# A change to a kernel

A Trainium2 kernel in raw Bass. Each change is traced through the code before it is run; then its result is given, and at the end why.

## The inputs

From the reference program:

~~~python
D_MODEL = 2048
BATCH = 1
SEQ = 512
DEPTH = 1
CHUNK = 64
WINDOW = 128
WINDOW_CHUNKS = WINDOW // CHUNK
ROPE_THETA = 10000.0
EPS = 1e-6
Q_BLOCK = 128
MASK_VALUE = -1e30
A_HEADS = 16
A_KV_HEADS = 2
A_HEAD_DIM = 64
A_WIDTH = A_HEADS * A_HEAD_DIM
B_HEADS = 8
B_Q_LORA = 512
B_KV_LORA = 256
B_NOPE = 128
B_ROPE = 64
B_V = 128
B_WIDTH = B_HEADS * B_V
MIX_WIDTH = A_WIDTH + B_WIDTH
A_Q_COLS = A_WIDTH
A_K_COLS = A_KV_HEADS * A_HEAD_DIM
A_V_COLS = A_KV_HEADS * A_HEAD_DIM
A_G_COLS = A_WIDTH
B_CQ_COLS = B_Q_LORA
B_CKV_COLS = B_KV_LORA
B_KR_COLS = B_ROPE
B_G_COLS = B_WIDTH
IN_COLS = A_Q_COLS + A_K_COLS + A_V_COLS + A_G_COLS + B_CQ_COLS + B_CKV_COLS + B_KR_COLS + B_G_COLS
kernel_name = "hybrid_swa_sink_mla_gated_block"
_drawn_inputs = setup_inputs
def setup_inputs(seed: int = 0) -> dict:
    key = jax.random.key(seed)
    ks = jax.random.split(key, 10)
    f32 = jnp.float32
    x = jax.random.normal(ks[0], (BATCH, SEQ, D_MODEL), f32)
    norm_in_w = 1.0 + 0.02 * jax.random.normal(ks[1], (D_MODEL,), f32)
    w_in = jax.random.normal(ks[2], (D_MODEL, IN_COLS), f32) * D_MODEL ** -0.5
    sinks_a = jax.random.normal(ks[3], (A_HEADS,), f32)
    q_a_norm_w = 1.0 + 0.02 * jax.random.normal(ks[4], (B_Q_LORA,), f32)
    w_q_b = jax.random.normal(ks[5], (B_Q_LORA, B_HEADS * (B_NOPE + B_ROPE)), f32) * B_Q_LORA ** -0.5
    kv_a_norm_w = 1.0 + 0.02 * jax.random.normal(ks[6], (B_KV_LORA,), f32)
    w_kv_b = jax.random.normal(ks[7], (B_KV_LORA, B_HEADS * (B_NOPE + B_V)), f32) * B_KV_LORA ** -0.5
    w_out = jax.random.normal(ks[8], (MIX_WIDTH, D_MODEL), f32) * MIX_WIDTH ** -0.5
    final_norm_w = 1.0 + 0.02 * jax.random.normal(ks[9], (D_MODEL,), f32)
    return {"x": x, "norm_in_w": norm_in_w, "w_in": w_in, "sinks_a": sinks_a,
            "q_a_norm_w": q_a_norm_w, "w_q_b": w_q_b, "kv_a_norm_w": kv_a_norm_w,
            "w_kv_b": w_kv_b, "w_out": w_out, "final_norm_w": final_norm_w}
def setup_inputs(seed=0):
    import zlib
    import numpy as np
    out = dict(_drawn_inputs(seed))
    spreads = {}
    factors = {'norm_in_w': 8.0,
     'sinks_a': 8.0,
     'q_a_norm_w': 8.0,
     'kv_a_norm_w': 8.0,
     'final_norm_w': 2.786}
    for name, (base, spread) in spreads.items():
        noise = np.random.default_rng([zlib.crc32(name.encode()), seed]).standard_normal(out[name].shape)
        drawn = base * np.exp(spread * noise) if base else spread * noise
        out[name] = __import__('jax').numpy.asarray(drawn.astype(out[name].dtype))
    for name, factor in factors.items():
        out[name] = (out[name] * factor).astype(out[name].dtype)
    return out
~~~

## The kernel

This version passes the check below. Parts that the changes do not touch are left out, as marked.

~~~python
from contextlib import ExitStack
import concourse.bass as bass
import numpy as np
from concourse import mybir
ALU = mybir.AluOpType
ACT = mybir.ActivationFunctionType
AX = mybir.AxisListType
F32 = mybir.dt.float32
F32R = mybir.dt.float32r
BF16 = mybir.dt.bfloat16
P = 128
D_MODEL, SEQ = 2048, 512
CHUNK = 64
EPS = 1e-6
MASK_VALUE = -1e30
A_HEADS, A_KV_HEADS, A_DIM = 16, 2, 64
B_HEADS, B_NOPE, B_ROPE, B_V = 8, 128, 64, 128
Q_LORA, KV_LORA = 512, 256
A_SCALE = A_DIM ** -0.5
B_SCALE = (B_NOPE + B_ROPE) ** -0.5
K_IN = D_MODEL // P
TOK = SEQ // P
A_TILES = A_HEADS * A_DIM // P
B_TILES = B_HEADS * B_V // P
MIX_TILES = A_TILES + B_TILES
CQ_T, CKV_T = Q_LORA // P, KV_LORA // P
CE = 1024
# ... lines 28 to 30 left out
KR_AT = 6
QA_LAST = 13
SPLIT_A_AT = QA0 + 14
# ... lines 34 to 37 left out
CHUNKS = WO0 + 32
RAW, HL = 2, 4
XS = 4
WARM = 14
AHEAD = 3
T_CQ, T_KR, T_QA, T_GT = 4, 8, 9, 17
T_PB = T_GT + 16
PAIRS = B_HEADS // 2
PB_TILES = 7
A_QUADS, A_CHUNKS = 4, SEQ // CHUNK
AT_SCORES = [{2: 0, 5: 1, 8: 2, 11: 3}] * 4
AT_TRANSPOSE = [{5: 0, 8: 1, 11: 2, 14: 3}] * 4
AT_PV = [{7: 0, 10: 1, 13: 2, 16: 3}] * 4
Q_SPLIT_AT, GATED_AT = 13, 1
LATENT_AT, LATENT_LOW_AT = {9: 0, 10: 1, 12: 2, 13: 3}, {10: (0,), 11: (1,), 13: (2, 3)}
B_STEPS = ("S0 F S1 L F T0 S2 F T1 S3 F T2 S4 F T3 S5 F S6 F V0 T4 S7 F T5 F T6 F T7 F").split()
B_PIECES = [((4, (0, 1)),), ((4, (2, 3)),), ((5, (0, 1)),), ((5, (2, 3)),), ((0, (0, 1)),), ((6, (0, 1)),), ((6, (2, 3)),),
            ((3, (0, 1)),), ((1, (0, 1)),), ((2, (0, 1)),), ()]
CHUNK_OF_TILE = (0, 2, 2, 0, 0, 1, 1)
TILE_ORDER = (4, 5, 0, 6, 3, 1, 2)
TILE_POS = {j: n for n, j in enumerate(TILE_ORDER)}
SPLIT = {j: n for n, j in enumerate(j for j in TILE_ORDER if j != 4)}
B_SPLITS, B_OWN_SPLITS = {4: 5, 5: 0, 6: 6, 8: 3}, [{0: (1,), 1: (2,)}, {0: (1,), 1: (2,)}, {0: (1,), 1: (2,)}, {0: (1, 2)}]
B_CHUNKS = [{2: (5,), 4: (6,), 10: (7,)}, {1: (8,), 3: (9,), 10: (10,)}, {1: (11,), 3: (12,), 10: (13,)},
            {1: (14,), 4: (15,), 6: (16,), 8: (17,), 10: (18,)}]
B_ROTARY = [{3: (0,), 4: (1, 2), 5: (3,), 6: (4,), 7: (5,)}] + [{2: (0,), 3: (1,), 4: (2, 3), 5: (4,), 6: (5,)}] * 3
B_ROTARY_FIRST, B_ROTARY_SECOND, B_ROTARY_HIGH = 8, 1, (0, 1, 1, 0)
B_TAKE = (9, 7, 7, 7)
T_BANK = (6, 6, 7, 6, 6, 6, 5, 6)
M_AT = {3: 2, 5: 3, 7: 4, 9: 5, 10: 6}
OUT_PIECES = [2, 1, 1, 1, 1, 1, 2, 2, 2, 1, 2]
def build(nc, w_stream, x_t, x_nat, gains, final_w, tables, out):
    with ExitStack() as ctx:
        def sem(name):
            return ctx.enter_context(nc.semaphore(name))
        def bank(name):
            return ctx.enter_context(nc.psum_tensor(name, [P, 512], F32))
        base = (nc.sbuf_base + 31) // 32 * 32
        place = [base]
        def at(name, shape, dt, offset):
            return nc.alloc_sbuf_tensor_at(name, shape, dt, offset=offset)
        def region(nbytes):
            start = place[0]
            place[0] += (nbytes + 31) // 32 * 32
            return start
# ... lines 83 to 85 left out
        KB = 1024
# ... lines 87 to 105 left out
        mask_b = at("mask_b", [P, SEQ], BF16, r_consts)
# ... lines 107 to 110 left out
        st_b = at("st_b", [P, 4, 4], F32, region(64))
# ... lines 112 to 114 left out
        r_rot = region(4096)
        cos_r = at("cos_r", [P, SEQ], F32, r_rot)
        sin_r = at("sin_r", [P, SEQ], F32, r_rot + 2048)
        gate_tmp = at("gate_tmp", [P, 2, SEQ], F32, r_rot)
        cos_b = [at("cos_b0", [P, SEQ], F32, r_x + 48 * KB), at("cos_b", [P, SEQ], F32, r_rot)]
        sin_b = [at("sin_b0", [P, SEQ], F32, r_x + 50 * KB), at("sin_b", [P, SEQ], F32, r_rot + 2048)]
        r_ckv = region(8192)
        ckv_hi = at("ckv_hi", [P, CKV_T, SEQ], F32R, r_ckv)
        ckv_lo = at("ckv_lo", [P, CKV_T, SEQ], F32R, r_ckv + 4096)
        fw = at("fw", [P, D_MODEL], F32, r_ckv)
        r_cq = region(8192)
        cq = at("cq", [P, CQ_T, SEQ], F32, r_cq)
        kr_hi = at("kr_hi", [P, SEQ], F32R, region(2048))
        kr_lo = at("kr_lo", [P, SEQ], F32R, region(2048))
        r_tmp = region(6144)
        t1 = at("t1", [P, SEQ], F32, r_tmp)
        t2 = at("t2", [P, SEQ], F32, r_tmp + 2048)
        t3 = at("t3", [P, SEQ], F32, r_tmp + 4096)
        t1_r, t2_r, t3_r = (at(f"t{n + 1}_r", [P, SEQ], F32R, r_tmp + 2048 * n) for n in range(3))
        r4 = region(36 * KB)
        xs = at("xs", [P, 2, CE], F32, r4)
        sq = at("sq", [P, 2, CE], F32, r4 + 8 * KB)
        sq_hi = at("sq_hi", [P, SEQ], F32R, r4 + 10 * KB)
        sq_lo = at("sq_lo", [P, SEQ], F32R, r4 + 12 * KB)
        acc = at("acc", [P, CE], F32, r4 + 16 * KB)
        ckv = at("ckv", [P, CKV_T, SEQ], F32, r4 + 20 * KB)
        v_t = at("v_t", [P, CHUNK + SEQ], F32, r4 + 24 * KB)
        qs = at("qs", [P, 2, A_CHUNKS, 2, CHUNK], F32R, r4)
        k_parts = at("k_parts", [P, 2, CHUNK + SEQ], F32R, r4 + 8 * KB)
        va = at("va", [P, A_CHUNKS, 2, A_DIM], F32R, r4 + 12 * KB + 512)
        pa = at("pa", [P, 2, 4, P], F32, r4 + 16 * KB + 512)
        o_low = at("o_low", [P, 2, 2, CHUNK], F32, r4 + 20 * KB + 512)
        pta_hi = at("pta_hi", [P, SEQ], F32R, r4 + 21 * KB + 512)
        pta_lo = at("pta_lo", [P, SEQ], F32R, r4 + 23 * KB + 512)
        k_dup = at("k_dup", [P, A_KV_HEADS, SEQ], F32, r4 + 26 * KB + 512)
        v_f = at("v_f", [P, A_CHUNKS, P], F32, r4 + 30 * KB + 512)
        qn_hi, qn_lo, kn_hi, kn_lo, qr, vb_hi, vb_lo = ([] for _ in range(7))
        for par, r in enumerate((r_x, r4)):
            for n, (kept, name) in enumerate(((qn_hi, "qn_hi"), (qn_lo, "qn_lo"), (kn_hi, "kn_hi"), (kn_lo, "kn_lo"), (qr, "qr"))):
                kept.append(at(f"{name}{par}", [P, 2, SEQ], F32R, r + 4 * KB * n))
            vb_hi.append(at(f"vb_hi{par}", [P, TOK, 2 * P], F32R, r + 20 * KB))
            vb_lo.append(at(f"vb_lo{par}", [P, TOK, 2 * P], F32R, r + 24 * KB))
        pb = at("pb", [P, 4, SEQ], F32, r4 + 28 * KB)
        m_at = [r_cq, r_x, r_x + 8 * KB, r_x + 16 * KB, r_x + 32 * KB, r_x + 40 * KB, r_x + 24 * KB, r_x + 48 * KB]
        mx_hi = [at(f"mx_hi{j}", [P, 2, SEQ], F32R, o) for j, o in enumerate(m_at)]
        mx_lo = [at(f"mx_lo{j}", [P, 2, SEQ], F32R, o + 4 * KB) for j, o in enumerate(m_at)]
        y = at("y", [P, TOK, D_MODEL], F32, r4)
        junk = at("junk", [P, SEQ], F32, r4 + 32 * KB)
        y_gained = at("y_gained", [P, SEQ], F32, r4 + 34 * KB)
        fin_t = at("fin_t", [P, 4], F32, region(16))
        HALF, BY_ACT = SEQ // 2, 896
        assert place[0] <= nc.sbuf_usable_end, place[0]
        xs_at = [xs[:, 0, :], xs[:, 1, :]] + [mixed[:, 2 * i:2 * i + 2, :].rearrange("p a b -> p (a b)") for i in range(2)]
        sq_at = [acc[:, :], sq[:, 0, :], sq[:, 1, :]] + [mixed[:, 2 * i:2 * i + 2, :].rearrange("p a b -> p (a b)") for i in range(2, 7)]
        B = [bank(f"bank{i}") for i in range(8)]
        def turned(w):
            u, n = w % 8, P * (w % 4 + 1)
            return B[T_BANK[u]][:, 0:n]
        w_landed = [sem(f"w_landed{i}") for i in range(RAW)]
        w_hi_ready, w_lo_ready, w_used = sem("w_hi_ready"), sem("w_lo_ready"), sem("w_used")
        x_landed = [sem(f"x_landed{i}") for i in range(XS)]
        x_first, x_hi_ready, x_lo_ready, x_squared, x_summed = sem("x_first"), sem("x_hi_ready"), sem("x_lo_ready"), sem("x_squared"), sem("x_summed")
        gains_landed, tables_landed, rot_landed = sem("gains_landed"), sem("tables_landed"), sem("rot_landed")
        fold_landed, kr_folded = sem("fold_landed"), sem("kr_folded")
        y0_landed, y_landed = sem("y0_landed"), sem("y_landed")
        consts_set = sem("consts_set")
        norm_hi, norm_sum, norm_total, norm_root, norm_recip = sem("norm_hi"), sem("norm_sum"), sem("norm_total"), sem("norm_root"), sem("norm_recip")
        proj_done, proj_evac, gate_evac = sem("proj_done"), sem("proj_evac"), sem("gate_evac")
        rotated, lat_scaled, lat_hi, lat_lo = sem("rotated"), sem("lat_scaled"), sem("lat_hi"), sem("lat_lo")
        v_turned, v_kept, squares = sem("v_turned"), sem("v_kept"), sem("squares")
        a_zeroed, a_q_hi, a_q_lo, a_kv_hi, a_kv_lo = sem("a_zeroed"), sem("a_q_hi"), sem("a_q_lo"), sem("a_kv_hi"), sem("a_kv_lo")
        a_scores, a_summed, a_max, a_shift, a_exp, a_recip, a_probs = sem("a_scores"), sem("a_summed"), sem("a_max"), sem("a_shift"), sem("a_exp"), sem("a_recip"), sem("a_probs")
        a_low = sem("a_low")
        a_turned, a_pt_hi, a_pt_lo, a_pv, a_out = sem("a_turned"), sem("a_pt_hi"), sem("a_pt_lo"), sem("a_pv"), sem("a_out")
        gate_silu, gated = sem("gate_silu"), sem("gated")
        cqs_split, b_hi, b_lo = sem("cqs_split"), sem("b_hi"), sem("b_lo")
        b_rot_evac, b_rot, b_rot_hi, b_rot_lo = sem("b_rot_evac"), sem("b_rot"), sem("b_rot_hi"), sem("b_rot_lo")
        b_mask, b_scores, b_max, b_exp, b_recip, b_probs = sem("b_mask"), sem("b_scores"), sem("b_max"), sem("b_exp"), sem("b_recip"), sem("b_probs")
        b_turned, b_pt_hi, b_pt_lo, b_pv, b_out = sem("b_turned"), sem("b_pt_hi"), sem("b_pt_lo"), sem("b_pv"), sem("b_out")
        m_hi, m_lo, m_lo_pool = sem("m_hi"), sem("m_lo"), sem("m_lo_pool")
        o_done, o_evac, o_squared, o_gained, o_sum, o_total, o_root = sem("o_done"), sem("o_evac"), sem("o_squared"), sem("o_gained"), sem("o_sum"), sem("o_total"), sem("o_root")
        o_recip, o_scaled, o_scaled_act, stored = sem("o_recip"), sem("o_scaled"), sem("o_scaled_act"), sem("stored")
        block = ctx.enter_context(nc.Block())
        @block.sync
        def _(sp):
            for j in range(8):
                if j >= RAW:
                    sp.wait_ge(w_lo_ready, j - 1)
                sp.dma_start(w_raw[:, j % RAW, :], w_stream[j, :, :]).then_inc(w_landed[j % RAW], 16)
                if j >= XS:
# ... lines 205 to 223 left out
        def _(pool):
            def low_part(c, s):
                pool.wait_ge(w_hi_ready, c + 1)
                pool.tensor_tensor(w_lo[:, s % HL, :], w_raw[:, s % RAW, :], w_hi[:, s % HL, :].bitcast(F32), ALU.subtract)\
                    .then_inc(w_lo_ready, 1)
            def b_tile_low(p, j):
                n, par = 6 * p + SPLIT[j], p % 2
                pool.wait_ge(b_hi, n + 1)
                src = b_tmp[:, n % 2, :]
                if j in (1, 2):
                    dst, hi = vb_lo[par][:, 2 * j - 2:2 * j, :], vb_hi[par][:, 2 * j - 2:2 * j, :]
                    src = src.rearrange("p (a b) -> p a b", a=2)
                else:
                    dst, hi = (kn_lo, kn_hi) if j in (0, 3) else (qn_lo, qn_hi)
                    dst, hi = dst[par][:, j in (3, 6), :], hi[par][:, j in (3, 6), :]
                pool.tensor_tensor(dst, src, hi.bitcast(F32), ALU.subtract).then_inc(b_lo, 1)
            def mixed_low(j):
                pool.wait_ge(m_hi, j + 1)
                if j == 6:
                    pool.wait_ge(b_lo, 6 * PAIRS)
                pool.tensor_tensor(mx_lo[j][:, :, :], mixed[:, 2 * j:2 * j + 2, :], mx_hi[j][:, :, :].bitcast(F32), ALU.subtract)\
                    .then_inc(m_lo_pool, 1)
# ... lines 246 to 292 left out
        def _(act):
            def high_part(c, s):
                act.wait_ge(w_landed[s % RAW], 8 * (c - s % RAW) + 16)
                if not isinstance(c, int) or c >= HL:
                    act.wait_ge(w_used, c - (HL - 1))
                act.activation(w_hi[:, s % HL, :], w_raw[:, s % RAW, :], ACT.Copy).then_inc(w_hi_ready, 1)
            def x_high(j):
                act.wait_ge(x_landed[j % XS], 16 * (j // XS + 1))
                for h in range(2):
                    k = 2 * j + h
                    ins = act.activation(x_hi[:, k, :], xs_at[j % XS][:, SEQ * h:SEQ * h + SEQ], ACT.Copy, scale=g_in[:, k:k + 1])
                    if k == 0:
                        ins.then_inc(x_first, 1)
                ins.then_inc(x_hi_ready, 1)
            def x_square(j):
                act.activation(sq_at[j], xs_at[j % XS], ACT.Square).then_inc(x_squared, 1)
            act.dma_start(gain[:, :], gains[:, :]).then_inc(gains_landed, 16)
            act.dma_start(ident[:, :], tables[:, 0:P]).then_inc(tables_landed, 16)
            def preload(func):
                act.activation(preloaded[:, :], eps[:, :], func)
# ... lines 313 to 324 left out
            def root(n, total, width):
                act.wait_ge(norm_total, n)
                act.wait_ge(consts_set, 1)
                act.activation(t2[:, :], total, ACT.Sqrt, bias=eps[:, :], scale=1.0 / width).then_inc(norm_root, 1)
            def a_split_k(t):
                act.wait_ge(a_scores, 4 * t)
                act.activation(k_parts[:, 0, CHUNK:], k_dup[:, t // 2, :], ACT.Copy).then_inc(a_kv_hi, 1)
            def a_split_v(t):
                act.wait_ge(a_pv, 4 * t + 1)
                g = t // 2
                act.activation(va[:, :, 0, :], v_f[:, :, 64 * g:64 * g + 64], ACT.Copy).then_inc(a_kv_hi, 1)
            def a_split_q(t):
                act.wait_ge(a_scores, 4 * t)
                for e in range(2):
                    h = slice(64 * e, 64 * e + 64)
                    act.activation(qs[h, :, :, e, :], mixed[h, 2 * t:2 * t + 2, :].rearrange("p m (c q) -> p m c q", q=CHUNK), ACT.Copy)\
                        .then_inc(a_q_hi, 1)
            for c in range(GT0):
# ... lines 343 to 362 left out
                if c == QA0 + 4:
# ... lines 364 to 366 left out
                    act.wait_ge(lat_scaled, 1)
                    act.activation(ckv_hi[:, :, :], ckv[:, :, :], ACT.Copy).then_inc(lat_hi, 1)
            def a_exps(t, u):
                slot = u % 2
                act.wait_ge(a_shift, A_QUADS * t + u + 1)
                st = st_a[:, slot, :, :]
                for k in range(4):
                    act.activation(B[4][:, P * k:P * k + P], pa[:, slot, k, :], ACT.Exp,
                                   bias=st[:, 1, k:k + 1], scale=A_SCALE, accum_out=st[:, 3, k:k + 1])
                act.activation(st[:, 4, :], st[:, 2, :], ACT.Exp).then_inc(a_exp, 1)
            def a_pt_high(t, u):
                act.wait_ge(a_turned, A_QUADS * t + u + 3)
                act.wait_ge(a_pv, A_QUADS * t + u + 1)
                act.activation(pta_hi[:, :], B[6][:, :], ACT.Copy).then_inc(a_pt_hi, 1)
            def a_low_halves(t, i):
                act.wait_ge(a_pv, A_QUADS * t + i + 2)
                by_head = B[7][:, :].rearrange("p (c m e q) -> p e m c q", c=2, m=2, e=2)
                act.activation(o_low[0:64, :, :, :], by_head[64:128, 0], ACT.Copy)
                act.activation(o_low[64:128, :, :, :], by_head[0:64, 1], ACT.Copy).then_inc(a_low, 1)
            for t in range(4):
                for hf in range(17):
# ... lines 388 to 401 left out
                    if hf in LATENT_AT and t == 3:
                        act.wait_ge(w_used, GT0 + 28)
                        k = LATENT_AT[hf]
                        act.activation(cqs_hi[:, k, :], cq[:, k, :], ACT.Copy).then_inc(cqs_split, 1)
                    if hf == 12 and t == 3:
                        act.wait_ge(w_used, GT0 + 30)
# ... lines 408 to 411 left out
                for ct in range(4):
                    act.wait_ge(gate_evac, 4 * t + (TOK + ct + 1))
                    dst = gate_tmp[:, ct, :] if ct < 2 else mixed[:, 2 * t + A_TILES + ct - 2, :]
                    act.activation(dst, dst, ACT.Silu).then_inc(gate_silu, 1)
            def b_rotary_high(p, h):
                own = slice(64 * h, 64 * h + 64)
                act.wait_ge(b_rot, p + 1)
                act.activation(qr[p % 2][own, h, :], t3[own, :], ACT.Copy, scale=B_SCALE).then_inc(b_rot_hi, 1)
            def b_tile_high(p, j):
                idx, n = PB_TILES * p + TILE_POS[j], 6 * p + SPLIT[j]
                par, bk = p % 2, B[idx % 4]
                scale = B_SCALE if j >= 5 else 1.0
                act.wait_ge(proj_done, T_PB + idx + 1)
                if p > 0:
                    act.wait_ge(b_lo, n - 1)
                    act.activation(b_tmp[:, n % 2, :], bk[:, :], ACT.Copy, scale=scale)
                if j in (1, 2):
                    dst, src = vb_hi[par][:, 2 * j - 2:2 * j, :], bk[:, :].rearrange("p (a b) -> p a b", a=2)
                else:
                    dst, src = {0: kn_hi, 3: kn_hi, 5: qn_hi, 6: qn_hi}[j][par][:, {0: 0, 3: 1, 5: 0, 6: 1}[j], :], bk[:, :]
                act.activation(dst, src, ACT.Copy, scale=scale).then_inc(b_hi, 1)
            def b_expo(w):
                u = w % 8
                n = P * (u % 4 + 1)
                act.wait_ge(b_max, w + 1)
                act.activation(B[4 + u % 2][:, 0:n], B[4 + u % 2][:, 0:n], ACT.Exp, bias=st_b[:, u % 4, 0:1], scale=-1.0,
                               accum_out=st_b[:, u % 4, 2:3]).then_inc(b_exp, 1)
            def b_pt_high(w):
                i = w % 4
                act.wait_ge(b_turned, w + 5)
                if i == 0:
                    act.wait_ge(b_pv, w // 4 + 1)
                act.activation(ptb_hi[:, 0:i + 1, P * i:P * i + P], turned(w).rearrange("p (a b) -> p a b", a=i + 1),
                               ACT.Copy).then_inc(b_pt_hi, 1)
            def mixed_high(j):
                if j == 0:
                    act.wait_ge(lat_lo, 2 + CQ_T)
                elif j < 3:
                    act.wait_ge(b_scores, 24)
                elif j == 3 or j == 6:
                    act.wait_ge(b_pv, 7)
# ... lines 453 to 456 left out
                if j >= 4:
                    act.wait_ge(b_out, 2 * (j - 4) + 3)
                act.activation(mx_hi[j][:, :, :], mixed[:, 2 * j:2 * j + 2, :], ACT.Copy).then_inc(m_hi, 1)
            act.wait_ge(w_used, PB0)
            b_tile_high(0, 5)
# ... lines 462 to 506 left out
            def out_squares(n):
                for t in range(TOK):
                    act.wait_ge(o_evac, 4 * n + (t + 5))
                    act.wait_ge(o_squared, 4 * n + (t + 1))
                    act.activation(junk[:, :], y[:, t, bass.ds(SEQ * n, SEQ)], ACT.Square, accum_out=sumsq[:, t, bass.ds(n, 1)]).then_inc(o_squared, 1)
# ... lines 512 to 523 left out
            for t in range(TOK - 1):
# ... lines 525 to 530 left out
                act.wait_ge(o_gained, 8 + t + 1)
                act.activation(y[:, t, 0:CE], y[:, t, 0:CE], ACT.Copy, scale=fin[:, t, 2:3]).then_inc(o_scaled_act, 1)
            act.wait_ge(o_evac, 12 + 3 + 5)
            act.wait_ge(o_squared, 12 + 3 + 1)
# ... lines 535 to 542 left out
            act.wait_ge(o_gained, 12)
            act.activation(y[:, 3, 0:BY_ACT], y[:, 3, 0:BY_ACT], ACT.Copy, scale=fin[:, 3, 2:3]).then_inc(o_scaled_act, 1)
            act.wait_ge(o_scaled_act, 4)
            act.dma_start(out[0, P * 3:, 0:BY_ACT], y[:, 3, 0:BY_ACT]).then_inc(stored, 16)
        @block.vector
        def _(dve):
# ... lines 549 to 558 left out
            def w_low(c):
                dve.wait_ge(w_hi_ready, c + 1)
                dve.tensor_tensor(w_lo[:, c % HL, :], w_raw[:, c % RAW, :], w_hi[:, c % HL, :].bitcast(F32), ALU.subtract).then_inc(w_lo_ready, 1)
            def x_sum(i):
                dve.wait_ge(x_squared, i + 1)
                if i >= 2:
                    dve.wait_ge(x_summed, i - 1)
                dve.tensor_tensor(acc[:, :], acc[:, :], sq_at[i], ALU.add).then_inc(x_summed, 1)
            for j in range(8):
                w_low(j)
# ... lines 569 to 583 left out
            def halves(total, hi, lo, n):
                dve.wait_ge(norm_hi, 2 * n - 1)
                dve.tensor_copy(hi[:, :], total).then_inc(norm_hi, 1)
                dve.wait_ge(norm_hi, 2 * n)
                return dve.tensor_tensor(lo[:, :], total, hi[:, :].bitcast(F32), ALU.subtract)
            dve.tensor_tensor(t1[:, :], acc[:, 0:SEQ], acc[:, SEQ:CE], ALU.add).then_inc(norm_hi, 1)
            halves(t1[:, :], t2_r, t3_r, 1).then_inc(norm_sum, 1)
            dve.wait_ge(norm_root, 1)
# ... lines 592 to 596 left out
            def rotate_terms(src, cos, sin, count, evac=proj_evac):
                dve.tensor_tensor(t1[:, :], src[:, :], cos[:, :], ALU.mult)
                for q in range(4):
                    o = q ^ 1
                    ins = dve.tensor_tensor(t2[32 * q:32 * q + 32, :], src[32 * o:32 * o + 32, :], sin[32 * q:32 * q + 32, :], ALU.mult)
                ins.then_inc(evac, 1)
                dve.wait_ge(evac, count)
# ... lines 604 to 649 left out
            dve.wait_ge(lat_scaled, 2)
            dve.tensor_tensor(t3[:, :], t1[:, :], t2[:, :], ALU.add).then_inc(norm_hi, 1)
            dve.wait_ge(fold_landed, 16)
            dve.wait_ge(norm_total, 3)
            dve.tensor_copy(fold_r[:, :], fold[:, :])
            halves(t3[:, :], t1_r, t2_r, 4).then_inc(rotated, 1)
            dve.wait_ge(kr_folded, 1)
            dve.tensor_copy(kr_hi[:, :], B[5][:, :]).then_inc(lat_hi, 1)
            dve.wait_ge(lat_hi, 2)
            dve.tensor_tensor(kr_lo[:, :], B[5][:, :], kr_hi[:, :].bitcast(F32), ALU.subtract).then_inc(lat_lo, 1)
            dve.wait_ge(norm_total, 3)
            dve.wait_ge(lat_lo, 1)
            dve.memset(k_parts[:, :, 0:CHUNK].bitcast(F32), 0.0).then_inc(a_zeroed, 1)
            dve.sem_inc(gate_evac, 4)
            def turn_queries(m):
                dve.wait_ge(proj_done, T_QA + 1 + m)
                dve.wait_ge(rotated, 2 + m)
                rotate_terms(B[m], cos_r, sin_r, T_QA + 1 + m)
                dve.tensor_tensor(mixed[:, m, :], t1[:, :], t2[:, :], ALU.add).then_inc(rotated, 1)
            def a_maxima(t, u):
                slot, n = u % 2, A_QUADS * t + u
# ... lines 671 to 685 left out
                dve.scalar_tensor_tensor(out=st[:, 1, :], in0=st[:, 0, :], scalar=-A_SCALE, op0=ALU.mult,
                                         in1=neg_sinks[:, of_quad], op1=ALU.min).then_inc(a_max, 1)
                dve.wait_ge(a_max, 2 * n + 2)
                dve.tensor_tensor(st[:, 2, :], st[:, 1, :], sinks[:, of_quad], ALU.add).then_inc(a_shift, 1)
            def a_normalise(t, u):
                slot, n = u % 2, A_QUADS * t + u
                st = st_a[:, slot, :, :]
                dve.wait_ge(a_exp, n + 1)
                dve.tensor_tensor(st[:, 5, :], st[:, 3, :], st[:, 4, :], ALU.add).then_inc(a_recip, 1)
                dve.wait_ge(a_recip, 2 * n + 1)
                dve.reciprocal(st[:, 5, :], st[:, 5, :]).then_inc(a_recip, 1)
                dve.wait_ge(a_recip, 2 * n + 2)
                dve.tensor_tensor(pa[:, slot, :, :], B[4][:, :].rearrange("p (a b) -> p a b", a=4), st[:, 5, :].unsqueeze(2).to_broadcast([P, 4, P]), ALU.mult)\
                    .then_inc(a_probs, 1)
            def a_pt_low(t, u):
                dve.wait_ge(a_pt_hi, A_QUADS * t + u + 1)
                dve.tensor_tensor(pta_lo[:, :], B[6][:, :], pta_hi[:, :].bitcast(F32), ALU.subtract).then_inc(a_pt_lo, 1)
            def a_take(t, i):
                dve.wait_ge(a_low, A_QUADS * t + i + 1)
                by_head = B[7][:, :].rearrange("p (c m e q) -> p e m c q", c=2, m=2, e=2)
                for e in range(2):
                    h = slice(64 * e, 64 * e + 64)
                    out_e = mixed[h, bass.ds(2 * t, 2), P * i:P * i + P].rearrange("p m (c q) -> p m c q", c=2)
                    ins = dve.tensor_tensor(out_e, by_head[h, e], o_low[h, :, :, :], ALU.add)
                ins.then_inc(a_out, 1)
            def a_split_k(t):
                dve.wait_ge(a_kv_hi, t + 1)
                dve.tensor_tensor(k_parts[:, 1, CHUNK:], k_dup[:, t // 2, :], k_parts[:, 0, CHUNK:].bitcast(F32), ALU.subtract).then_inc(a_kv_lo, 1)
            def a_split_v(t):
                dve.wait_ge(a_kv_hi, t + 2)
                g = t // 2
                dve.tensor_tensor(va[:, :, 1, :], v_f[:, :, 64 * g:64 * g + 64], va[:, :, 0, :].bitcast(F32), ALU.subtract)\
                    .then_inc(a_kv_lo, 1)
            def a_split_q(t):
                for e in range(2):
                    h, o = slice(64 * e, 64 * e + 64), slice(64 - 64 * e, 128 - 64 * e)
                    dve.wait_ge(a_q_hi, 2 * t + e + 1)
                    ins = dve.tensor_tensor(qs[o, :, :, e, :], mixed[h, 2 * t:2 * t + 2, :].rearrange("p m (c q) -> p m c q", q=CHUNK),
                                            qs[h, :, :, e, :].bitcast(F32), ALU.subtract)
                ins.then_inc(a_q_lo, 1)
            def gate(t):
                for ct in range(2):
                    dve.wait_ge(gate_silu, 4 * t + ct + 1)
                    dve.wait_ge(a_out, 4 * t + 5)
                    dve.tensor_tensor(mixed[:, 2 * t + ct, :], mixed[:, 2 * t + ct, :], gate_tmp[:, ct, :], ALU.mult).then_inc(gated, 1)
# ... lines 731 to 736 left out
            for t in range(4):
# ... lines 738 to 761 left out
                for ct in range(4):
# ... lines 763 to 765 left out
                    dst = gate_tmp[:, ct, :] if ct < 2 else mixed[:, 2 * t + A_TILES + ct - 2, :]
                    dve.tensor_tensor(dst, B[ct][:, :], rstd[:, :], ALU.mult).then_inc(gate_evac, 1)
                    if ct == 1:
                        a_take(t, AT_PV[t][16])
            def b_rotary(p, part):
                bk, own = B[(PB_TILES * p + TILE_POS[4]) % 4], min(p, 1)
                if part == 0:
                    dve.wait_ge(proj_done, T_PB + PB_TILES * p + TILE_POS[4] + 1)
                    dve.wait_ge(rot_landed, 32 * own + 32)
                    if p > 0:
                        dve.wait_ge(b_rot_lo, 2 * p)
                if part < 4:
                    o = part ^ 1
                    dve.tensor_tensor(t2[32 * part:32 * part + 32, :], bk[32 * o:32 * o + 32, :], sin_b[own][32 * part:32 * part + 32, :], ALU.mult)
                elif part == 4:
                    dve.tensor_tensor(t1[:, :], bk[:, :], cos_b[own][:, :], ALU.mult).then_inc(b_rot_evac, 1)
                else:
                    dve.wait_ge(b_rot_evac, p + 1)
                    dve.tensor_tensor(t3[:, :], t1[:, :], t2[:, :], ALU.add).then_inc(b_rot, 1)
            def b_tile_low(j):
                par, bk = 0, B[TILE_POS[j] % 4]
# ... lines 787 to 794 left out
                else:
                    dst, hi, src = kn_lo[par][:, j // 3, :], kn_hi[par][:, j // 3, :], bk[:, :]
                dve.tensor_tensor(dst, src, hi.bitcast(F32), ALU.subtract).then_inc(b_lo, 1)
            def b_rotary_low(p, h):
                own, other = slice(64 * h, 64 * h + 64), slice(64 - 64 * h, 128 - 64 * h)
                dve.wait_ge(b_rot_hi, 2 * p + h + 1)
                dve.scalar_tensor_tensor(out=qr[p % 2][other, h, :], in0=t3[own, :], scalar=B_SCALE, op0=ALU.mult,
                                         in1=qr[p % 2][own, h, :].bitcast(F32), op1=ALU.subtract).then_inc(b_rot_lo, 1)
            def b_maxima(w):
                u = w % 8
                n = P * (u % 4 + 1)
                dve.wait_ge(b_scores, w + 1)
                sc = B[4 + u % 2][:, 0:n]
                dve.tensor_tensor_reduce(sc, sc, mask_b[:, SEQ - n:], -1.0, 3e38, ALU.add, ALU.min, st_b[:, u % 4, 0:1]).then_inc(b_max, 1)
            def b_normalise(w):
                u = w % 8
                n = P * (u % 4 + 1)
                dve.wait_ge(b_exp, w + 1)
                dve.reciprocal(st_b[:, u % 4, 3:4], st_b[:, u % 4, 2:3]).then_inc(b_recip, 1)
                dve.wait_ge(b_recip, w + 1)
                dve.wait_ge(b_turned, w + 1)
                dve.tensor_scalar(pb[:, u % 4, 0:n], B[4 + u % 2][:, 0:n], st_b[:, u % 4, 3:4], None, ALU.mult).then_inc(b_probs, 1)
            def b_pt_low(w):
                i = w % 4
                dve.wait_ge(b_pt_hi, w + 1)
                dve.tensor_tensor(ptb_lo[:, 0:i + 1, P * i:P * i + P], turned(w).rearrange("p (a b) -> p a b", a=i + 1),
                                  ptb_hi[:, 0:i + 1, P * i:P * i + P].bitcast(F32), ALU.subtract).then_inc(b_pt_lo, 1)
            def b_take(head):
                dve.wait_ge(b_pv, head + 2)
                m = mixed[:, A_TILES + head, :]
                dve.tensor_tensor(m, B[7][:, :], m, ALU.mult).then_inc(b_out, 1)
            dve.memset(mask_b[:, :], 0.0).then_inc(b_mask, 1)
            dve.wait_ge(b_mask, 1)
            dve.memset(mask_b[0:CHUNK, SEQ - CHUNK:], MASK_VALUE).then_inc(b_mask, 1)
            for part in range(6):
                b_rotary(0, part)
            dve.wait_ge(b_mask, 2)
            b_tile_low(5)
            b_rotary_low(0, 0)
            b_tile_low(0)
            b_rotary_low(0, 1)
            for j in (6, 3):
                b_tile_low(j)
            dve.wait_ge(gate_silu, 16)
            for p in range(PAIRS):
                f, late = 0, None
                for step in B_STEPS:
# ... lines 842 to 883 left out
            def residual(n, t):
                dve.wait_ge(o_done, 4 * n + (t + 1))
                ys = y[:, t, bass.ds(SEQ * n, SEQ)]
                dve.tensor_tensor(ys, B[t][:, :], ys, ALU.add).then_inc(o_evac, 1)
            for t in range(TOK):
                residual(0, t)
# ... lines 890 to 906 left out
            dve.wait_ge(o_total, 1)
            dve.tensor_scalar(fin_t[:, 2:3], fin[:, 3, 0:1], 1.0 / D_MODEL, EPS, ALU.mult, ALU.add).then_inc(o_sum, 1)
            dve.wait_ge(o_done, 16)
            for h in range(2):
                ys = y[:, 3, 3 * SEQ + HALF * h:3 * SEQ + HALF * h + HALF]
                dve.tensor_tensor(ys, B[3][:, HALF * h:HALF * h + HALF], ys, ALU.add).then_inc(o_evac, 1)
            dve.wait_ge(o_evac, 12 + 3 + 6)
            dve.scalar_tensor_tensor(out=junk[:, HALF:], in0=ys, scalar=1.0, op0=ALU.mult, in1=ys, op1=ALU.mult, accum_out=fin_t[:, 1:2])\
# ... lines 915 to 926 left out
        def _(pe):
            def three(dst, ah, al, bh, bl, start, stop, frees_chunk=False):
                ins = pe.matmul(dst, ah, bh, start=start, stop=False)
                if frees_chunk:
                    ins.then_inc(w_used, int(frees_chunk))
                pe.matmul(dst, al, bh, start=False, stop=False)
                return pe.matmul(dst, ah, bl, start=False, stop=stop)
            def columns(s, banks, tiles, ks, frees_chunk, width=SEQ):
                for ct in tiles:
                    for n, k in enumerate(ks):
                        o = width * n + P * ct
                        ins = three(B[banks[ct]][:, :], w_hi[:, s % HL, o:o + P], w_lo[:, s % HL, o:o + P],
                                    x_hi[:, k, :], x_lo[:, k, :], k == 0, k == K_IN - 1, frees_chunk and ct == tiles[0] and n == 0)
                    if ks[-1] == K_IN - 1:
                        ins.then_inc(proj_done, 1)
            def rotary_key(half):
                for n in range(8):
                    k, both = 8 * half + n, w_hi[:, (KR0 + half) % HL, P * n:P * n + P]
                    ins = pe.matmul(B[4][:, :], both, x_hi[:, k, :], start=k == 0, stop=False)
                    if n == 0:
                        ins.then_inc(w_used, 1)
                    ins = pe.matmul(B[4][:, :], both, x_lo[:, k, :], start=False, stop=k == K_IN - 1)
                if half == 1:
                    ins.then_inc(proj_done, 1)
# ... lines 951 to 982 left out
            pe.wait_ge(consts_set, 2)
            def added(bk, table, hi, lo):
                pe.matmul(bk[:, :], table[:, :], hi[:, :], start=True, stop=False)
                return pe.matmul(bk[:, :], table[:, :], lo[:, :], start=False, stop=True)
            pe.wait_ge(norm_sum, 1)
            added(B[7], ones_r, t2_r, t3_r).then_inc(norm_total, 1)
            for s in range(8):
                pe.wait_ge(w_lo_ready, CQ0 + s + 1)
# ... lines 991 to 994 left out
            for s in range(QA_LAST):
# ... lines 996 to 1003 left out
                for ct in range(4):
                    if s == 7 and ct == 2:
                        pe.wait_ge(rotated, 2)
                        pe.wait_ge(norm_root, 3)
                        added(B[5], fold_r, t1_r, t2_r).then_inc(kr_folded, 1)
                    if s == 8 and ct == 1:
                        pe.wait_ge(lat_lo, 2)
# ... lines 1011 to 1017 left out
                if s == 3:
# ... lines 1019 to 1023 left out
                    pe.wait_ge(norm_sum, 2)
                    added(B[4], ones_r, t1_r, t2_r).then_inc(norm_total, 1)
                    pe.wait_ge(norm_sum, 3)
                    added(B[5], ones_r, sq_hi, sq_lo).then_inc(norm_total, 1)
            for ct in range(4):
                for s in range(QA_LAST, 16):
# ... lines 1030 to 1034 left out
            def a_score(t, u):
                if t > 0 or u > 0:
                    pe.wait_ge(a_probs, A_QUADS * t + u)
                else:
                    pe.wait_ge(proj_evac, T_QA + 6)
                for c in range(2):
                    keys = slice(CHUNK * (2 * u + c), CHUNK * (2 * u + c) + P)
                    by_part = B[4 + c][:, :].rearrange("p (l m b) -> p l m b", l=2, m=2)
                    for m in range(2):
                        q = qs[:, m, 2 * u + c, :, :].rearrange("p e q -> p (e q)")
                        ins = pe.matmul(by_part[:, :, m, :], q, k_parts[:, :, keys], start=m == 0, stop=m == 1)
                ins.then_inc(a_scores, 1)
            def a_transpose(t, u):
                slot = u % 2
                pe.wait_ge(a_probs, A_QUADS * t + u + 1)
                pe.wait_ge(a_pt_lo, A_QUADS * t + u + 1)
                if t == 0 and u == 0:
                    pe.wait_ge(proj_evac, T_QA + 7)
                for k in range(4):
                    ins = pe.transpose(B[6][:, P * k:P * k + P], pa[:, slot, k, :], ident[:, :])
                ins.then_inc(a_turned, 1)
            def a_product(t, i):
                pe.wait_ge(a_pt_lo, A_QUADS * t + i + 2)
                pe.wait_ge(a_out, A_QUADS * t + i + 1)
                if t == 0 and i == 0:
                    pe.wait_ge(proj_evac, T_QA + 8)
                if i == 0:
                    pe.wait_ge(a_kv_lo, t // 2 * 2 + 2)
                for c in range(2):
                    v, of_chunk = va[:, 2 * i + c, :, :].rearrange("p a b -> p (a b)"), slice(2 * P * c, 2 * P * c + 2 * P)
                    pe.matmul(B[7][:, of_chunk], v, pta_hi[:, of_chunk], start=c == 0, stop=False)
                    ins = pe.matmul(B[7][:, of_chunk], v, pta_lo[:, of_chunk], start=False, stop=c == 1)
                ins.then_inc(a_pv, 1)
# ... lines 1068 to 1086 left out
            def bank_free(idx):
                if idx < 4:
                    pe.wait_ge(gate_evac, 4 * 4 + idx + 1)
                    return
                p, pos = divmod(idx - 4, PB_TILES)
                j = TILE_ORDER[pos]
                if j == 4:
                    pe.wait_ge(b_rot_evac, p + 1)
                elif p == 0:
                    pe.wait_ge(b_lo, SPLIT[j] + 1)
                else:
                    pe.wait_ge(b_hi, 6 * p + SPLIT[j] + 1)
# ... lines 1099 to 1126 left out
            def b_score(w):
                h, i, par = w % 8 // 4, w % 4, w // 8 % 2
                n = P * (i + 1)
                if w >= 2:
                    pe.wait_ge(b_probs, w - 1)
                if w % 8 == 1 and w > 1:
                    pe.wait_ge(b_pt_lo, w - 1)
                if i == 0:
                    pe.wait_ge(b_rot_lo, 2 * (w // 8) + h + 1)
                    pe.wait_ge(b_lo, 6 * (w // 8) + (2, 4)[h])
                dst = B[4 + w % 2][:, 0:n]
                q = slice(P * i, P * i + P)
                pe.matmul(dst, qr[par][:, h, q], kr_hi[:, 0:n], start=True, stop=False)
                pe.matmul(dst, qr[par][:, h, q], kr_lo[:, 0:n], start=False, stop=False)
                three(dst, qn_hi[par][:, h, q], qn_lo[par][:, h, q], kn_hi[par][:, h, 0:n], kn_lo[par][:, h, 0:n], False, True).then_inc(b_scores, 1)
            def b_transpose(w):
                pe.wait_ge(b_probs, w + 1)
                if T_BANK[w % 8] == 5:
                    pe.wait_ge(b_probs, w + 2)
                elif T_BANK[w % 8] == 7:
                    pe.wait_ge(b_out, w // 4 + 1)
                    pe.wait_ge(a_out, 17)
                elif w > 0 and T_BANK[(w - 1) % 8] != 6:
                    pe.wait_ge(b_pt_lo, w)
                else:
# ... lines 1152 to 1155 left out
            def b_product(head):
                h, par = head % 2, head // 2 % 2
                pe.wait_ge(b_pt_lo, 4 * head + 5)
                pe.wait_ge(b_out, head + 1)
                if head % 2 == 0:
                    pe.wait_ge(b_lo, 6 * (head // 2) + 6)
                for kt in range(TOK):
                    v = slice(P * h, P * h + P)
                    ins = three(B[7][:, P * kt:SEQ], vb_hi[par][:, kt, v], vb_lo[par][:, kt, v],
                                ptb_hi[:, kt, P * kt:SEQ], ptb_lo[:, kt, P * kt:SEQ], kt == 0, kt == TOK - 1)
                ins.then_inc(b_pv, 1)
            def mixed_split(s):
                if s < 7:
                    pe.wait_ge(m_lo_pool, s + 1)
                else:
                    pe.wait_ge(m_lo, 1)
            def out_rows(n, s, t, frees_chunk):
                slot = (WO0 + s) % HL
                for kk in range(2):
                    ins = three(B[t][:, :], mx_hi[s][:, kk, P * t:P * t + P], mx_lo[s][:, kk, P * t:P * t + P],
                                w_hi[:, slot, SEQ * kk:SEQ * kk + SEQ], w_lo[:, slot, SEQ * kk:SEQ * kk + SEQ],
                                s == 0 and kk == 0, s == 7 and kk == 1, frees_chunk and kk == 0)
                if s == 7:
                    ins.then_inc(o_done, 1)
# ... lines 1180 to 1209 left out
            def out_chunks(n, chunks):
                for s in chunks:
                    pe.wait_ge(w_lo_ready, 8 * n + (WO0 + s + 1))
                    mixed_split(s)
                    for t in range(TOK):
                        if s == 0:
                            pe.wait_ge(o_evac, 4 * n + (t + 1))
                        out_rows(n, s, t, t == 0)
# ... lines 1218 to 1226 left out
def laid_out_weights(w_in, w_q_b, w_kv_b, w_out):
    def cols(*parts):
        return np.concatenate(parts, axis=1)
    def chunked(w, ks):
        k, c = w.shape
        return w.reshape(k // (P * ks), ks, P, c).transpose(0, 2, 1, 3).reshape(-1, P, ks * c)
# ... lines 1233 to 1249 left out
        qr = chunked(q[:, h, B_NOPE:].reshape(Q_LORA, -1), 4)
# ... lines 1251 to 1256 left out
def rotary_tables():
    half = A_DIM // 2
    inv_freq = np.float32(1) / (np.float32(10000.0) ** (np.arange(0, A_DIM, 2, dtype=np.float32) / np.float32(A_DIM)))
    ang = np.arange(SEQ, dtype=np.float32)[None, :] * inv_freq.astype(np.float32)[:, None]
    cos, sin = np.cos(ang.astype(np.float64)), np.sin(ang.astype(np.float64))
    assert half == 32 and A_DIM == B_ROPE
    cos = np.concatenate([cos] * 4, axis=0)
    sin = np.concatenate([-sin, sin] * 2, axis=0)
    fold = np.tile(np.eye(P // 2), (2, 2))
    return np.ascontiguousarray(np.concatenate([np.eye(P), cos, sin, fold], axis=1).astype(np.float32))
def kernel(x, norm_in_w, w_in, sinks_a, q_a_norm_w, w_q_b, kv_a_norm_w, w_kv_b, w_out, final_norm_w):
# ... lines 1268 to 1282 left out
    args = [nc.dram_tensor(name, a.shape, mybir.dt.from_np(a.dtype), kind="ExternalInput").ap() for name, a in arrays.items()]
    args.append(nc.dram_tensor("out", (1, SEQ, D_MODEL), F32, kind="ExternalOutput").ap())
# ... lines 1285 to 1288 left out
~~~

## The check

Each version is built for the chip and then run in the instruction-level simulator with its race detector on. The run must end, and the outputs must be finite and agree with the reference within bounds. A version can fail by a data race, a semaphore race, a deadlock, NaN or inf, wrong values, a read of memory that it has not written, or a refusal by the build. The simulator fills memory that was never written with NaN and refuses most reads of bytes that still belong to an earlier tile.

## Change 1, to the kernel above

~~~diff
--- before.py
+++ after.py
@@ -124,8 +124,10 @@
         fw = at("fw", [P, D_MODEL], F32, r_ckv)
         r_cq = region(8192)
         cq = at("cq", [P, CQ_T, SEQ], F32, r_cq)
-        kr_hi = at("kr_hi", [P, SEQ], F32R, region(2048))
-        kr_lo = at("kr_lo", [P, SEQ], F32R, region(2048))
+        r_kr = region(4096)
+        kr_hi = at("kr_hi", [P, SEQ], F32R, r_kr)
+        kr_lo = at("kr_lo", [P, SEQ], F32R, r_kr + 2048)
+        kr_parts = at("kr_parts", [P, 2, SEQ], F32R, r_kr)
         r_tmp = region(6144)
         t1 = at("t1", [P, SEQ], F32, r_tmp)
         t2 = at("t2", [P, SEQ], F32, r_tmp + 2048)
@@ -148,10 +150,11 @@
         pta_lo = at("pta_lo", [P, SEQ], F32R, r4 + 23 * KB + 512)
         k_dup = at("k_dup", [P, A_KV_HEADS, SEQ], F32, r4 + 26 * KB + 512)
         v_f = at("v_f", [P, A_CHUNKS, P], F32, r4 + 30 * KB + 512)
-        qn_hi, qn_lo, kn_hi, kn_lo, qr, vb_hi, vb_lo = ([] for _ in range(7))
+        qn_hi, qn_lo, kn_hi, kn_lo, qr, vb_hi, vb_lo, kn_parts = ([] for _ in range(8))
         for par, r in enumerate((r_x, r4)):
             for n, (kept, name) in enumerate(((qn_hi, "qn_hi"), (qn_lo, "qn_lo"), (kn_hi, "kn_hi"), (kn_lo, "kn_lo"), (qr, "qr"))):
                 kept.append(at(f"{name}{par}", [P, 2, SEQ], F32R, r + 4 * KB * n))
+            kn_parts.append(at(f"kn_parts{par}", [P, 2, 2, SEQ], F32R, r + 8 * KB))
             vb_hi.append(at(f"vb_hi{par}", [P, TOK, 2 * P], F32R, r + 20 * KB))
             vb_lo.append(at(f"vb_lo{par}", [P, TOK, 2 * P], F32R, r + 24 * KB))
         pb = at("pb", [P, 4, SEQ], F32, r4 + 28 * KB)
@@ -162,6 +165,7 @@
         junk = at("junk", [P, SEQ], F32, r4 + 32 * KB)
         y_gained = at("y_gained", [P, SEQ], F32, r4 + 34 * KB)
         fin_t = at("fin_t", [P, 4], F32, region(16))
+        low_scores = at("low_scores", [P, P], F32, region(512))
         HALF, BY_ACT = SEQ // 2, 896
         assert place[0] <= nc.sbuf_usable_end, place[0]
         xs_at = [xs[:, 0, :], xs[:, 1, :]] + [mixed[:, 2 * i:2 * i + 2, :].rearrange("p a b -> p (a b)") for i in range(2)]
@@ -189,6 +193,7 @@
         gate_silu, gated = sem("gate_silu"), sem("gated")
         cqs_split, b_hi, b_lo = sem("cqs_split"), sem("b_hi"), sem("b_lo")
         b_rot_evac, b_rot, b_rot_hi, b_rot_lo = sem("b_rot_evac"), sem("b_rot"), sem("b_rot_hi"), sem("b_rot_lo")
+        b_low_kept = sem("b_low_kept")
         b_mask, b_scores, b_max, b_exp, b_recip, b_probs = sem("b_mask"), sem("b_scores"), sem("b_max"), sem("b_exp"), sem("b_recip"), sem("b_probs")
         b_turned, b_pt_hi, b_pt_lo, b_pv, b_out = sem("b_turned"), sem("b_pt_hi"), sem("b_pt_lo"), sem("b_pv"), sem("b_out")
         m_hi, m_lo, m_lo_pool = sem("m_hi"), sem("m_lo"), sem("m_lo_pool")
@@ -433,6 +438,13 @@
             def b_expo(w):
                 u = w % 8
                 n = P * (u % 4 + 1)
+                if u % 4 == 0:
+                    if w == 0:
+                        act.wait_ge(b_mask, 3)
+                    act.wait_ge(b_scores, w + 1)
+                    low = B[4 + u % 2][:, P:2 * P]
+                    act.activation(low_scores[:, 0:CHUNK], low[:, 0:CHUNK], ACT.Copy).then_inc(b_low_kept, 1)
+                    act.activation(low_scores[CHUNK:, CHUNK:], low[CHUNK:, CHUNK:], ACT.Copy).then_inc(b_low_kept, 1)
                 act.wait_ge(b_max, w + 1)
                 act.activation(B[4 + u % 2][:, 0:n], B[4 + u % 2][:, 0:n], ACT.Exp, bias=st_b[:, u % 4, 0:1], scale=-1.0,
                                accum_out=st_b[:, u % 4, 2:3]).then_inc(b_exp, 1)
@@ -804,8 +816,11 @@
                 u = w % 8
                 n = P * (u % 4 + 1)
                 dve.wait_ge(b_scores, w + 1)
-                sc = B[4 + u % 2][:, 0:n]
-                dve.tensor_tensor_reduce(sc, sc, mask_b[:, SEQ - n:], -1.0, 3e38, ALU.add, ALU.min, st_b[:, u % 4, 0:1]).then_inc(b_max, 1)
+                sc, added = B[4 + u % 2][:, 0:n], mask_b[:, SEQ - n:]
+                if u % 4 == 0:
+                    dve.wait_ge(b_low_kept, w // 2 + 2)
+                    added = low_scores[:, :]
+                dve.tensor_tensor_reduce(sc, sc, added, -1.0, 3e38, ALU.add, ALU.min, st_b[:, u % 4, 0:1]).then_inc(b_max, 1)
             def b_normalise(w):
                 u = w % 8
                 n = P * (u % 4 + 1)
@@ -826,6 +841,7 @@
             dve.memset(mask_b[:, :], 0.0).then_inc(b_mask, 1)
             dve.wait_ge(b_mask, 1)
             dve.memset(mask_b[0:CHUNK, SEQ - CHUNK:], MASK_VALUE).then_inc(b_mask, 1)
+            dve.memset(low_scores[0:CHUNK, CHUNK:], MASK_VALUE).then_inc(b_mask, 1)
             for part in range(6):
                 b_rotary(0, part)
             dve.wait_ge(b_mask, 2)
@@ -1136,6 +1152,12 @@
                     pe.wait_ge(b_lo, 6 * (w // 8) + (2, 4)[h])
                 dst = B[4 + w % 2][:, 0:n]
                 q = slice(P * i, P * i + P)
+                if i == 0:
+                    by_part = B[4 + w % 2][:, 0:2 * P].rearrange("p (l k) -> p l k", l=2)
+                    pe.matmul(by_part, qr[par][:, h, q], kr_parts[:, :, 0:P], start=True, stop=False)
+                    pe.matmul(by_part, qn_hi[par][:, h, q], kn_parts[par][:, :, h, 0:P], start=False, stop=False)
+                    pe.matmul(dst, qn_lo[par][:, h, q], kn_hi[par][:, h, 0:P], start=False, stop=True).then_inc(b_scores, 1)
+                    return
                 pe.matmul(dst, qr[par][:, h, q], kr_hi[:, 0:n], start=True, stop=False)
                 pe.matmul(dst, qr[par][:, h, q], kr_lo[:, 0:n], start=False, stop=False)
                 three(dst, qn_hi[par][:, h, q], qn_lo[par][:, h, q], kn_hi[par][:, h, 0:n], kn_lo[par][:, h, 0:n], False, True).then_inc(b_scores, 1)
~~~

### Trace

1. The diff, in order.
 - `kr_hi` and `kr_lo` move into one `region(4096)`, with `kr_parts` [P,2,SEQ] over both.
 - `kn_parts{par}` [P,2,2,SEQ] F32R is added at `r + 8 * KB` for both parities.
 - `low_scores` [P,P] F32 is added in its own `region(512)`.
 - The semaphore `b_low_kept` is added.
 - `b_expo` gains, for `u % 4 == 0`, waits on `b_mask` and `b_scores` and two ACT copies from PSUM bank 4 columns 128..255 to `low_scores`.
 - `b_maxima` takes `low_scores` in place of the mask slice for `u % 4 == 0`, after a wait on `b_low_kept`.
 - A third DVE memset writes a block of `low_scores` and increments `b_mask`.
 - `b_score` for `i == 0` issues three matmuls, two of them 256 columns wide, and returns.

2. `kr_parts`: do its halves hold what the matmul expects? Two regions of 2048 bytes were adjacent before and total 4096 now. `kr_hi` is at `r_kr`, `kr_lo` at `r_kr + 2048`, and one row of SEQ F32R is 2048 bytes. So `kr_parts[:, 0, :]` is high and `kr_parts[:, 1, :]` is low. The writers are `dve.tensor_copy(kr_hi...)` and the subtraction into `kr_lo`, whose `lat_lo` increment comes before the increments of all later DVE compute instructions. `b_score` waits on `b_rot_lo`, incremented by a DVE compute instruction much later. The bytes are written.

3. `kn_parts`: the loop puts n=2 (`kn_hi`) at r+8 KB and n=3 (`kn_lo`) at r+12 KB, each 2 heads of 2048 bytes. A [2,2,SEQ] view is part, then head, 4096 bytes between parts. `kn_parts[par][:, :, h, 0:P]` picks high and low of head h. Is the low half complete? For w=0, h=0 the wait is `b_lo` 2: `SPLIT` is {5:0, 0:1, 6:2, 3:3, 1:4, 2:5}, so tiles 5 and 0 are split. For w=4, `b_lo` 4 covers tiles 6 and 3. For w=24, p=3, it is 18+2=20. Each low part follows its high part, so these waits cover both names.

4. Matmul arithmetic for i=0: n=128, `dst` is columns 0..127 of bank 4, and `by_part` is columns 0..255 of that bank, inside 2 KiB. The first matmul has `start=True` over 256 columns. The second adds `qn_hi` times high and low. The third adds `qn_lo` times `kn_hi` to columns 0..127 only, where the bits are set. High sums land in 0..127, low sums in 128..255; together they are the same five products as before. Only the third increments `b_scores`; the Trainium skill's TensorE page says matmuls complete in program order, so the count covers all three.

5. Can the wider bank 4 write meet someone else? w is 0,4,8,..., always even, so the bank is always `B[4]`. Window w-2 used the same bank, and `pe.wait_ge(b_probs, w - 1)` means `b_normalise(w - 2)` has read it. `T_BANK` names only 5, 6 and 7, so no transpose goes there. For w=0 no such wait exists, though none of the projection tiles uses bank 4 either (`B[idx % 4]`). Earlier A work in bank 4 is read by `a_normalise`, which precedes the DVE writes that `b_rot_lo` reports. Nothing else opens.

6. ACT copies against DVE in bank 4: ACT waits `b_scores >= w + 1`, then reads columns 128..255. DVE waits `b_low_kept >= w // 2 + 2`: w=0 gives 2, w=4 gives 4, w=8 gives 6, w=28 gives 16. Each i=0 window adds exactly 2 from ACT in FIFO order, so 2*(w/4)+2 = w/2+2 matches. DVE touches the bank only after both copies; no ACT against DVE overlap arises.

7. Reuse of `low_scores`: ACT writes it for w=4 after `b_expo(0)` waited `b_max` 1, which DVE raises once the read at w=0 is complete. The w=8 case goes the same way by `b_max` 5. Closed by `act.wait_ge(b_max, w + 1)`.

8. Could the waits form a cycle? For w=0, ACT waits `b_mask` 3. DVE issues the three memsets before its first `b_rotary`, and none needs ACT's expo. DVE at `b_maxima(w)` then waits for ACT's copies, and those wait only on PE's `b_scores`. PE's `b_score(w)` needs `b_probs` w-1, of an earlier window. Left-out lines order the steps, but `b_expo(w)` already needed `b_max` w+1, so ACT already sat behind the scores. `dve.wait_ge(b_mask, 2)` is met after the second memset by in-order increments.

9. Operands: `tensor_tensor_reduce` takes `sc` from PSUM and `low_scores` from SBUF, one PSUM input, F32 throughout. The ACT copies start at partitions 0 and 64 with 4-byte elements. Both are legal.

10. Who writes each byte of `low_scores` before `added = low_scores[:, :]` reads all 128 x 128? The blocks are:
 - partitions 0..63, columns 0..63: `low_scores[0:CHUNK, 0:CHUNK]`, written by the first copy;
 - partitions 0..63, columns 64..127: the memset to `MASK_VALUE`;
 - partitions 64..127, columns 64..127: the second copy, `low_scores[CHUNK:, CHUNK:]`;
 - partitions 64..127, columns 0..63: no writer among those three.
 Could another name cover that block? `low_scores` has its own `region(512)`, allocated after `fin_t`, and no printed `at(...)` shares that offset. `place[0]` only advances, so regions do not overlap. No later line stores there either.

11. Is that block really needed? Partitions are queries, since `qr[..][:, h, q]` is stationary, and columns are keys. The old mask hid keys 64..127 from queries 0..63 only. Queries 64..127 see keys 0..63, so their low score part for those keys belongs in this block, and the sum is read for it. The copied source is `low[CHUNK:, CHUNK:]`, 64 columns instead of 128. At w=0 the DVE instruction therefore reads 64 x 64 words that were never written, filled with NaN; the exponentials and the head outputs would follow. This happens on every schedule at the first window.

12. Weighing: the ordering, counts, aliasing and PSUM accumulation all close. The one fault is the unwritten quarter of `low_scores`, certain and met at `b_maxima(0)`. NaN in the outputs would be its consequence; the read of unwritten memory comes first. The forecast is a failure by an uninitialised read.

Verdict before the run: it reads memory that it has not written, or goes out of bounds (chance of passing: 3 in 100).

### Result

The version read memory that it had not written, or went out of bounds.

~~~text
RuntimeError: Attempt to read data for sbuf tensor kr_parts_88 (id: 45) accessed memory that's potentially conflicting with
  - kr_hi_86 (line 78, 
~~~

## Trying a fix

The message, cut after `line 78, `, refuses a read through `kr_parts_88` (id 45) because its bytes conflict with `kr_hi_86`. Line 78 is the allocation inside `at`. DVE writes the key through `kr_hi` and `kr_lo`; `b_score(0)` first reads it through `kr_parts`, a third allocation added by the change. Step 2 closed the bytes but not their owner. `kn_parts` over `kn_hi` and `kn_lo` repeats the slip in the next matmul. A repair needs one allocation per pair, with the old names as views, so writers and both widths of read share it. Changing the reads alone would undo the wide matmuls. Steps 10 and 11 found a second fault, met later: the lower left block of `low_scores` is unwritten and needs the full-width copy.

~~~diff
--- before.py
+++ after.py
@@ -126,7 +126,6 @@
         cq = at("cq", [P, CQ_T, SEQ], F32, r_cq)
         r_kr = region(4096)
-        kr_hi = at("kr_hi", [P, SEQ], F32R, r_kr)
-        kr_lo = at("kr_lo", [P, SEQ], F32R, r_kr + 2048)
         kr_parts = at("kr_parts", [P, 2, SEQ], F32R, r_kr)
+        kr_hi, kr_lo = kr_parts[:, 0, :], kr_parts[:, 1, :]
         r_tmp = region(6144)
         t1 = at("t1", [P, SEQ], F32, r_tmp)
@@ -153,7 +152,9 @@
         qn_hi, qn_lo, kn_hi, kn_lo, qr, vb_hi, vb_lo, kn_parts = ([] for _ in range(8))
         for par, r in enumerate((r_x, r4)):
-            for n, (kept, name) in enumerate(((qn_hi, "qn_hi"), (qn_lo, "qn_lo"), (kn_hi, "kn_hi"), (kn_lo, "kn_lo"), (qr, "qr"))):
+            for n, kept, name in ((0, qn_hi, "qn_hi"), (1, qn_lo, "qn_lo"), (4, qr, "qr")):
                 kept.append(at(f"{name}{par}", [P, 2, SEQ], F32R, r + 4 * KB * n))
             kn_parts.append(at(f"kn_parts{par}", [P, 2, 2, SEQ], F32R, r + 8 * KB))
+            kn_hi.append(kn_parts[par][:, 0, :, :])
+            kn_lo.append(kn_parts[par][:, 1, :, :])
             vb_hi.append(at(f"vb_hi{par}", [P, TOK, 2 * P], F32R, r + 20 * KB))
             vb_lo.append(at(f"vb_lo{par}", [P, TOK, 2 * P], F32R, r + 24 * KB))
@@ -445,5 +446,5 @@
                     low = B[4 + u % 2][:, P:2 * P]
                     act.activation(low_scores[:, 0:CHUNK], low[:, 0:CHUNK], ACT.Copy).then_inc(b_low_kept, 1)
-                    act.activation(low_scores[CHUNK:, CHUNK:], low[CHUNK:, CHUNK:], ACT.Copy).then_inc(b_low_kept, 1)
+                    act.activation(low_scores[CHUNK:, :], low[CHUNK:, :], ACT.Copy).then_inc(b_low_kept, 1)
                 act.wait_ge(b_max, w + 1)
                 act.activation(B[4 + u % 2][:, 0:n], B[4 + u % 2][:, 0:n], ACT.Exp, bias=st_b[:, u % 4, 0:1], scale=-1.0,
~~~

Every printed write and read of the split keys now goes through one allocation at the old offsets, so the ownership refusal should end. The full-width copy fills the last quarter of `low_scores` and leaves the counts of `b_low_kept` unchanged. Space is unchanged. The risks are a left-out use of a name that only a tensor handle accepts, and the order of ACT and DVE steps in the left-out loops, where `b_maxima` now waits for `b_expo`. Passing is likely. Chance of passing: 80 in 100.

The patched version failed with a data race.

~~~text
RaceCondition: Single-core race (core 0)
WRITE(low_scores_142) without proper synchronization with prior op WRITE(low_scores_142) which is Activation instruction #278, but this WRITE is only synchronized with Activation instructions through #272.
Prior Instruction I-1003 : ACT Activation wait:S[b_scores]>=1 out=[dt.float32@low_scores_142_set:[[128, 128], [1, 64]]] in=[dt.float32@bank4_set+128:[[512, 128], [1, 64]], 0, 1, 0] func=ActivationFunctionType.Copy  update:S[b_low_kept]++1
Current Instruction I-1004 : ACT Activation out=[dt.float32@low_scores_142_set+8192:[[128, 64], [1, 128]]] in=[dt.float32@bank4_set+32896:[[512, 64], [1, 128]], 0, 1, 0] func=ActivationFunctionType.Copy  update:S[b_low_kept]++1
~~~

### A second try, on top of the first

The refusal of `kr_parts` is gone, so that half of the first try held. The other half was wrong, and so was step 10: `low_scores` had no unwritten block. I-1003 writes `[[128, 128], [1, 64]]`, which is `low_scores[:, 0:CHUNK]`: all 128 partitions, columns 0..63. It already fills the block that step 10 called unwritten. I-1004 is the copy that the first try widened: from +8192, partition 64, it writes 64 partitions by 128 columns. Both write partitions 64..127, columns 0..63, and ACT has no wait between them; the write is synchronized only through #272, the prior one is #278. The repair is to return the second copy to `[CHUNK:, CHUNK:]`. With the memset the three writers then cover the tile once each. A wait between the copies would only order a needless second write.

~~~diff
--- before.py
+++ after.py
@@ -446,5 +446,5 @@
                     low = B[4 + u % 2][:, P:2 * P]
                     act.activation(low_scores[:, 0:CHUNK], low[:, 0:CHUNK], ACT.Copy).then_inc(b_low_kept, 1)
-                    act.activation(low_scores[CHUNK:, :], low[CHUNK:, :], ACT.Copy).then_inc(b_low_kept, 1)
+                    act.activation(low_scores[CHUNK:, CHUNK:], low[CHUNK:, CHUNK:], ACT.Copy).then_inc(b_low_kept, 1)
                 act.wait_ge(b_max, w + 1)
                 act.activation(B[4 + u % 2][:, 0:n], B[4 + u % 2][:, 0:n], ACT.Exp, bias=st_b[:, u % 4, 0:1], scale=-1.0,
~~~

The two copies no longer share a byte, and the memset owns partitions 0..63, columns 64..127, so every byte has one writer and the race closes. The run had already reached the copies of the first window, which shows that the shared allocations pass its wide matmuls. Later windows reuse the tile behind `b_max`. What remains is a deadlock from the left-out step order or a conflict in a later pair; both look unlikely. Chance of passing: 88 in 100.

The patched version passed the check.

The run confirms that single allocations with views pass the check and that the second copy was right as first written; it was not run on a chip. For the aliasing the patch only quiets the check: the printed addresses, matmuls and waits stay those of change 1, and nothing of the change is given up. The `kn_parts` hunk was not tested alone. No printed line shows another place to mend.

## Why change 1 failed

The rule comes from the check, which refuses most reads that break it: bytes are read under the allocation that wrote them, and right addresses are not enough. Before the change each matmul read the split keys under the names that the vector and other engines had written, so the rule was met. That `kn_parts` would have been refused in its old form is likely, not run. The code indicates that a chip would not be harmed: addresses hold the intended halves, and `b_rot_lo` and `b_lo` order the writes before the reads. That was not run on a chip.

The race of the first try came from its own wider copy. Two writes to the same bytes need an order that the race detector accepts, and it took none from the two copies standing one after the other on ACT. In change 1 they were disjoint, so none was needed.

The trace in hindsight. The outcome was forecast by a wrong cause. Steps 10 to 12 decided it, and their claim of an unwritten block is false; step 11 is right that the block is needed. Step 10 gives the first copy only "partitions 0..63, columns 0..63"; the code writes `low_scores[:, 0:CHUNK]` from `low[:, 0:CHUNK]`, all 128 partitions. Step 11's "64 x 64 words that were never written" is therefore 0 words, and its "64 columns instead of 128" omits the first copy. Step 12's "unwritten quarter of `low_scores`" does not exist. Step 12 is also false where it says that the aliasing closes. Step 2's "The bytes are written" holds for addresses but skips the name, and step 3 makes the same omission when it says the waits "cover both names".

To carry over. When a change adds a second allocation over live SBUF bytes and reads through it, check that the bytes were written under the name being read, and not only at the right addresses. Before calling a block unwritten, expand each writer's slices, a bare `:` included.
